# A change to a kernel

A Trainium2 kernel in Tile. Each change is traced through the code before it is run; then its result is given, and at the end why.

## The inputs

From the reference program:

~~~python
D_MODEL = 1024
BATCH = 1
SEQ = 1024
DEPTH = 1
CHUNK = 64
Q_BLOCK = 128
MLA_WIDTH = D_MODEL // 2
MLA_V_DIM = 64
MLA_HEADS = MLA_WIDTH // MLA_V_DIM
MLA_QK_NOPE = 64
MLA_QK_ROPE = 32
MLA_Q_RANK = D_MODEL // 4
MLA_KV_RANK = D_MODEL // 8
ROPE_THETA = 10000.0
GDN_WIDTH = D_MODEL // 4
GDN_HEAD_DIM = 64
GDN_HEADS = GDN_WIDTH // GDN_HEAD_DIM
GDN_CONV = 4
POOL_WIDTH = D_MODEL - MLA_WIDTH - GDN_WIDTH
POOL_WINDOWS = (2, 4, 8, 16)
POOL_GROUPS = 4
POOL_GROUP_DIM = POOL_WIDTH // POOL_GROUPS
MIX_WIDTH = MLA_WIDTH + GDN_WIDTH + POOL_WIDTH
IN_SIZES = (MLA_Q_RANK, MLA_KV_RANK, MLA_QK_ROPE, GDN_WIDTH, GDN_WIDTH, GDN_WIDTH, GDN_WIDTH, GDN_HEADS, GDN_HEADS, POOL_WIDTH)
IN_PROJ_DIM = sum(IN_SIZES)
N_GROUPS = 4
EXPERTS_PER_GROUP = 8
N_EXPERTS = N_GROUPS * EXPERTS_PER_GROUP
TOP_K = 2
EXPERT_FF = D_MODEL // 4
MOE_BLOCK = 128
DEEPNORM_ALPHA = (2 * DEPTH) ** 0.25
DEEPNORM_BETA = (8 * DEPTH) ** -0.25
LN_EPS = 1e-5
RMS_EPS = 1e-6
F32 = jnp.float32
def setup_inputs(seed=0):
    out = dict(first_inputs(seed))
    for name, value in second_inputs(seed + 1).items():
        if name != "x":
            out[name + "_2"] = value
    return out
def setup_inputs(seed=0):
    import zlib
    import numpy as np
    out = dict(_drawn_inputs(seed))
    spreads = {}
    factors = {'mla_q_norm': 8.0,
     'mla_kv_norm': 6.065,
     'gdn_out_norm': 3.46,
     'pool_scale': 3.654,
     'router_b_group': 8.0,
     'router_b_expert': 8.0,
     'ffn1_norm_2': 2.93,
     'mix_norm_2': 4.642,
     'na_rpb_2': 8.0,
     'ssm_lam_re_2': 64.0,
     'ssm_lam_im_2': 18.203,
     'ssm_log_dt_2': 18.929,
     'ssm_b_re_2': 35.968,
     'ssm_b_im_2': 37.375,
     'ssm_c_re_2': 35.597,
     'ssm_c_im_2': 35.936,
     'ssm_glu_b_2': 64.0,
     'ffn2_norm_2': 3.345,
     'ple_norm_2': 51.744}
    for name, (base, spread) in spreads.items():
        noise = np.random.default_rng([zlib.crc32(name.encode()), seed]).standard_normal(out[name].shape)
        drawn = base * np.exp(spread * noise) if base else spread * noise
        out[name] = __import__('jax').numpy.asarray(drawn.astype(out[name].dtype))
    for name, factor in factors.items():
        out[name] = (out[name] * factor).astype(out[name].dtype)
    return out
~~~

## The kernel

This version passes the check below. Parts that the changes do not touch are left out, as marked.

~~~python
import itertools
import math
from contextlib import ExitStack
import numpy as np
import concourse.bass as bass
import concourse.tile as tile
from concourse import mybir
from concourse._compat import with_exitstack
import concourse._compat as _compat
def _quiet(msg, *args, **kwargs):
    pass
_compat.warn_once_per_call_stack = _quiet
_compat.log.warn_once_per_call_stack = _quiet
F32 = mybir.dt.float32
F32R = mybir.dt.float32r
BF16 = mybir.dt.bfloat16
I32 = mybir.dt.int32
AF = mybir.ActivationFunctionType
ALU = mybir.AluOpType
AX = mybir.AxisListType
PSUM = bass.MemoryType.PSUM
DRAM = bass.MemoryType.DRAM
D = 1024
T = 1024
NH = 512
HEADS = 8
NEG = -1.0e30
ALPHA = 2.0 ** 0.25
LN_EPS = 1e-5
RMS_EPS = 1e-6
# ... lines 31 to 33 left out
    same = (p[:, None] // 64) == (p[None, :] // 64)
# ... lines 35 to 85 left out
VEC = {}
def _vec(name, width):
    VEC[name] = (sum(w for _, w in VEC.values()), width)
# ... lines 89 to 92 left out
NVEC = sum(w for _, w in VEC.values())
# ... lines 94 to 98 left out
    def put(name, a):
        s, w = VEC[name]
        v[:, s:s + w] = a
# ... lines 102 to 181 left out
    o["w2_out"] = ctile(np.asarray(x["w_out_2"])[0])
# ... lines 183 to 190 left out
def kernel_body(ctx: ExitStack, tc: tile.TileContext, I, C, out, taps=None, stop=99):
    nc = tc.nc
    taps = taps or {}
    sb = ctx.enter_context(tc.tile_pool(name="sb", bufs=1))
    pp = ctx.enter_context(tc.tile_pool(name="pp", bufs=1, space=PSUM))
    dr = ctx.enter_context(tc.tile_pool(name="dr", bufs=1, space=DRAM))
    def unit(tag, bufs):
        return lambda name="u", dt=F32: sb.tile([128, NH], dt, name=name, tag=tag, bufs=bufs)
    tA, tB, tC, tD, tE, tW = (unit(n, k) for n, k in (("A", 26), ("B", 16), ("C", 8), ("D", 10), ("E", 8), ("W", 12)))
    def raw(name="raw", cols=1024):
        return sb.tile([128, cols], F32, name=name, tag="raw", bufs=3)
    def tmp(name="tmp"):
        return sb.tile([128, NH], F32, name=name, tag="tmp", bufs=4)
    def tmpG(name="tmpG"):
        return sb.tile([128, NH], F32, name=name, tag="tmpG", bufs=2)
    def sub(name):
        return sb.tile([128, 1024], F32, name=name, tag="sub", bufs=2)
    def bank(tag, bufs):
        return lambda name="b": pp.tile([128, NH], F32, name=name, tag=tag, bufs=bufs)
    bkA, bkP, bkB = bank("bA", 3), bank("bP", 3), bank("bB", 2)
    def small(cols, name, dt=F32, bufs=2):
        return sb.tile([128, cols], dt, name=name, tag=f"s_{name}", bufs=bufs)
    def const(cols, name, dt=F32):
        return sb.tile([128, cols], dt, name=name)
    def late(cols, name):
        return sb.tile([128, cols], F32, name=name, tag="late", bufs=1)
    def tap(name, dst, src):
        if name in taps:
            nc.sync.dma_start(dst(taps[name]), src)
# ... lines 220 to 224 left out
    ident, run64, tot0, tot1, strict, lowerT, ropesel, before = (sqm(i) for i in range(8))
    ones = const(128, "ones")
    nc.vector.memset(ones, 1.0)
    def vec(name, j, w=1):
        s = VEC[name][0]
        return vecs[:, s + j:s + j + w]
    half = lambda h: slice(h * NH, (h + 1) * NH)
    def hilo(hi, lo, src):
        nc.scalar.copy(hi, src)
        nc.vector.tensor_sub(lo, src, hi.bitcast(F32))
    def mm3(ps, wh, wl, xh, xl, s, e):
        nc.tensor.matmul(ps, wh, xh, start=s, stop=False)
        nc.tensor.matmul(ps, wh, xl, start=False, stop=False)
        nc.tensor.matmul(ps, wl, xh, start=False, stop=e)
    class W2:
        def __init__(self, src, cols, alloc=None, eng=None, stage=None):
            r = (stage or raw)("raw")
            (eng or nc.sync).dma_start(r[:, :cols], src)
            self.parts = []
            for s in range(0, cols, NH):
                n = min(NH, cols - s)
                hi, lo = (alloc or tW)("wh", F32R), (alloc or tW)("wl", F32R)
                hilo(hi[:, :n], lo[:, :n], r[:, s:s + n])
                self.parts.append((hi, lo))
        def __call__(self, a, n):
            hi, lo = self.parts[a // NH]
            a %= NH
            return hi[:, a:a + n], lo[:, a:a + n]
    def rstd_rows(ps_ms, n, dim, eps):
        x = small(n, f"rx{n}", bufs=2 if n < 8 else 1)
        nc.vector.tensor_scalar(x, ps_ms, 1.0 / dim, eps, op0=ALU.mult, op1=ALU.add)
        s = small(n, f"rs{n}", bufs=2 if n < 8 else 1)
        nc.scalar.activation(s, x, AF.Sqrt)
        r = small(n, f"rr{n}", bufs=2 if n < 8 else 1)
        nc.vector.reciprocal(r, s)
        nc.vector.tensor_mul(s, r, r)
        nc.vector.tensor_mul(s, s, x)
        nc.vector.tensor_scalar(s, s, -0.5, 1.5, op0=ALU.mult, op1=ALU.add)
        nc.vector.tensor_mul(r, r, s)
        return r
    def sum_squares(srcs, bank):
        acc = tmp("acc")
        for i, s in enumerate(srcs):
            if i == 0:
                nc.scalar.activation(acc, s, AF.Square)
            else:
                t = tmp("sqt")
                nc.scalar.activation(t, s, AF.Square)
                nc.vector.tensor_add(acc, acc, t)
        for j in range(4):
            nc.tensor.matmul(bank[:, j:j + 1], acc[:, j * 128:(j + 1) * 128], ones[:, 0:1], start=True, stop=True)
    def bcast_rows(cols, bank):
        for j in range(4):
            nc.tensor.matmul(bank[:, j * 128:(j + 1) * 128], cols[:, j:j + 1].to_broadcast([128, 128]), ident,
                             start=True, stop=True)
    def rms_bcast(srcs, dim, alloc=bkA):
        b = alloc("ssq")
        sum_squares(srcs, b)
        r = rstd_rows(b[:, 0:4], 4, dim, RMS_EPS)
        b2 = alloc("rst")
        bcast_rows(r, b2)
        return b2
    cact = const(8, "cact")
    nc.scalar.activation(cact, vec("c", 0, 8), AF.Silu)
    def mod_sums(c0, alloc):
        acc = [alloc("macc") for _ in range(2)]
        for k in range(8):
            r = raw()
            nc.sync.dma_start(r, I["w_mod"][k * 128:(k + 1) * 128, c0:c0 + 1024])
            for s in range(2):
                if k == 0:
                    nc.vector.tensor_scalar_mul(acc[s], r[:, half(s)], cact[:, k:k + 1])
                else:
                    nc.vector.scalar_tensor_tensor(acc[s], r[:, half(s)], cact[:, k:k + 1], acc[s],
                                                   op0=ALU.mult, op1=ALU.add)
        return acc
    xt = {}
    def load_x(t, alloc=tB):
        a, b = alloc("x0"), alloc("x1")
        nc.scalar.dma_start(a, I["x"][t * 128:(t + 1) * 128, 0:512])
        nc.scalar.dma_start(b, I["x"][t * 128:(t + 1) * 128, 512:1024])
        return a, b
# ... lines 307 to 334 left out
    def proj_fm(j, h, w):
        b = bkA()
        for k in range(8):
            mm3(b, *w(k * 128, 128), *hT[k, h], k == 0, k == 7)
        return b
    def w_in_tile(j):
        return W2(I["w_in_fm"][j].rearrange("p k f -> p (k f)"), 1024)
# ... lines 342 to 413 left out
    yT = dr.tile([D, T], F32, name="yT")
    def store_yT(row, h, ps, scale=None, alloc=tmp):
        y = alloc("yo")
        if scale is None:
            nc.scalar.copy(y, ps)
        else:
            nc.scalar.mul(y, ps, scale)
        nc.sync.dma_start(yT[row * 128:(row + 1) * 128, half(h)], y)
        tap("yT", lambda a: a[row * 128:(row + 1) * 128, half(h)], y)
# ... lines 423 to 527 left out
        hi, lo = ckn[t // 4]
# ... lines 529 to 535 left out
    d_blk = dr.tile([3, 128, 1024], F32, name="d_blk")
    d_qk = dr.tile([8, 128, NH], F32, name="d_qk")
    d_kq = dr.tile([8, 128, NH], F32, name="d_kq")
    Am, m1 = {}, {}
    for t in range(8):
# ... lines 541 to 564 left out
        X, E = tA("X"), tA("E")
# ... lines 566 to 568 left out
        nc.scalar.activation(E, E, AF.Exp, scale=-1.0)
# ... lines 570 to 640 left out
    S, S_ = {}, late(512, "S")
# ... lines 642 to 706 left out
    SPLIT = {1: [1], 2: [2], 3: [3], 4: [4], 5: [3, 2], 6: [3, 3], 7: [4, 3], 8: [4, 4]}
    ym, hq, P_, cur = {}, {}, {}, {}
    def head_in(hd):
        w = W2(I["w_qk"][hd], 320)
        qT, kT = {}, {}
        for h in range(2):
# ... lines 713 to 721 left out
            kT[h] = kr[hd % 2, h]
            hilo(kT[h][0][0:64, :], kT[h][1][0:64, :], b[0:64, :])
        hq[hd] = qT, kT, small(8, "rsum")
    def scores(hd, qb):
# ... lines 726 to 729 left out
        for n in SPLIT[qb + 1]:
            b = bkA("sc")
            c = 0
            while c < n:
                kk = k0 + c
                m = min(n - c, 4 - kk % 4)
                kh, kl = (a[:, (kk % 4) * 128:(kk % 4 + m) * 128] for a in kT[kk // 4])
                mm3(b[:, c * 128:(c + m) * 128], qh, ql, kh, kl, True, kk + m < qb + 1)
                c += m
            k0 += n
            banks.append((b, n))
        b, n = banks[-1]
        nc.tensor.matmul(b[:, n * 128 - 64:n * 128], mrow[0:1, 0:128], mrow[0:1, 128:192], start=False, stop=True)
        mx = small(2, "mx", bufs=4)
        for i, (b, n) in enumerate(banks):
            nc.vector.tensor_reduce(mx[:, i:i + 1], b[:, 0:n * 128], axis=AX.X, op=ALU.max)
        if len(banks) == 2:
            nc.vector.tensor_max(mx[:, 0:1], mx[:, 0:1], mx[:, 1:2])
        nb = small(1, "nb", bufs=4)
        nc.vector.tensor_scalar_mul(nb, mx[:, 0:1], -scale)
        sm = small(2, "sm", bufs=4)
        P = []
        for i, (b, n) in enumerate(banks):
            p_ = tE("P")
            nc.scalar.activation(p_[:, 0:n * 128], b[:, 0:n * 128], AF.Exp, bias=nb, scale=scale, accum_out=sm[:, i:i + 1])
            P.append((p_, n))
        if len(banks) == 2:
            nc.vector.tensor_add(sm[:, 0:1], sm[:, 0:1], sm[:, 1:2])
        nc.vector.reciprocal(rsum[:, qb:qb + 1], sm[:, 0:1])
        P_[hd, qb] = P
    def weigh(hd, qb):
        kk = 0
        bo = cur["bo"]
        for i, (p_, n) in enumerate(P_.pop((hd, qb))):
            b = bkP("pt")
            for c in range(n):
                nc.tensor.transpose(b[:, c * 128:(c + 1) * 128], p_[:, c * 128:(c + 1) * 128], ident)
            pt = tE("PT")
            if (qb + i) % 2:
                nc.scalar.copy(pt[:, 0:n * 128], b[:, 0:n * 128])
# ... lines 770 to 775 left out
    def head_out(hd):
        bo, rsum = cur["bo"], hq.pop(hd)[2]
        if hd % 2 == 0:
            cur["ym"] = [tE("ym") for h in range(2)]
        ym = cur["ym"]
        for h in range(2):
# ... lines 782 to 790 left out
    modrows = dr.tile([4, 1024], F32, name="modrows")
    def mod_row(i):
        acc = sub("macc")
        for k in range(8):
            r = raw()
            nc.sync.dma_start(r, I["w_mod"][k * 128:(k + 1) * 128, 2048 + i * 1024:3072 + i * 1024])
            if k == 0:
                nc.vector.tensor_scalar_mul(acc, r, cact[:, k:k + 1])
            else:
                nc.vector.scalar_tensor_tensor(acc, r, cact[:, k:k + 1], acc, op0=ALU.mult, op1=ALU.add)
        bm = sub("bm")
        nc.sync.dma_start(bm[0:1, :], I["rows"][i:i + 1, :])
        for h in range(2):
# ... lines 804 to 809 left out
    LEAD = 1
# ... lines 811 to 827 left out
    def brow(src, i, alloc):
        if alloc is sub:
            a = sub("row")
            nc.scalar.dma_start(a, src[i:i + 1, :].to_broadcast([128, 1024]))
            return [a[:, half(h)] for h in range(2)]
        a = [alloc("row") for _ in range(2)]
        for h in range(2):
            nc.scalar.dma_start(a[h], src[i:i + 1, half(h)].to_broadcast([128, NH]))
        return a
    wo = [W2(I["w_out"][k * 128:(k + 1) * 128, :], 1024, (tW, tW, tW, tC, tC, tD, tD, tE)[k]) for k in range(8)]
    gt1, lg = brow(modrows, 0, sub), brow(I["rows"], 4, sub)
    sc2, sh2, lb = brow(modrows, 2, tE), brow(modrows, 1, tE), brow(I["rows"], 5, tA)
    yt = {}
    wr = late(288, "wr")
# ... lines 842 to 847 left out
    def layer_norm(r, g, b, outs):
        st = small(12, "st")
        for h in range(2):
            nc.vector.bn_stats(st[:, h * 6:(h + 1) * 6], r[h])
        mv = small(2, "mv")
        nc.vector.bn_aggr(mv, st.rearrange("p (h c) -> p h c", h=2))
        rs = rstd_rows(mv[:, 1:2], 1, 1.0, LN_EPS)
        for h in range(2):
            nc.vector.tensor_scalar(outs[h], r[h], mv[:, 0:1], rs, op0=ALU.subtract, op1=ALU.mult)
            nc.vector.tensor_mul(outs[h], outs[h], g[h])
            nc.gpsimd.tensor_add(outs[h], outs[h], b[h])
    h2d = [dr.tile([T, NH], F32, name=f"h2d{n}") for n in range(2)]
    r1d = [dr.tile([T, NH], F32, name=f"r1d{n}") for n in range(2)]
    bl = bkB("bl")
    def load_yt(h, ks):
        for k in ks:
            yt[k, h] = W2(yT[k * 128:(k + 1) * 128, half(h)], NH, tA)
    def load_xr(t):
        xr = raw("xr")
        nc.scalar.dma_start(xr, I["x"][t * 128:(t + 1) * 128, :])
        return xr
# ... lines 869 to 871 left out
    for t in range(8):
        xr = xr_next
        x1 = [tB("x1") for _ in range(2)]
        for n in range(2):
            b = bkA()
            for k in range(8):
                yh, yl = yt[k, t // 4]((t % 4) * 128, 128)
                mm3(b, yh, yl, *wo[k](n * NH, NH), k == 0, k == 7)
            u = tmp("u")
            nc.vector.tensor_mul(u, b, gt1[n])
            nc.vector.scalar_tensor_tensor(xr[:, half(n)], xr[:, half(n)], ALPHA, u, op0=ALU.mult, op1=ALU.add)
# ... lines 883 to 886 left out
        layer_norm([xr[:, half(h)] for h in range(2)], lg, lb, x1)
        h2 = [tD("h2") for _ in range(2)]
        for h in range(2):
            tap("x1", lambda a: a[t * 128:(t + 1) * 128, half(h)], x1[h])
# ... lines 891 to 896 left out
        for h in range(2):
            b = bkP()
            for k in range(4):
                nc.tensor.transpose(b[:, k * 128:(k + 1) * 128], h2[h][:, k * 128:(k + 1) * 128], ident)
            hT_ = tmp("h2T")
            nc.scalar.copy(hT_, b)
            for k in range(4):
# ... lines 904 to 908 left out
    pages, room = [], [0]
    def ctile(name, cols, dt=F32):
        if dt != F32:
            return const(cols, name, dt)
        if room[0] < cols:
            pages.append(tE("page"))
            room[0] = NH
        room[0] -= cols
        return pages[-1][:, NH - room[0] - cols:NH - room[0]]
    v3 = lambda a, n: a.rearrange("p (t c) -> p t c", t=8)
    V = nc.vector
    L = ctile("L", 288)
    V.tensor_add(v3(L, 36), v3(bl[:, 0:288], 36), br[:, None, :].to_broadcast([128, 8, 36]))
    L3 = v3(L, 36)
    def first_max(z, n, name):
        m, d, o, q = ctile(name + "m", 8), ctile(name + "d", 8 * n), ctile(name + "o", 8 * n), ctile(name + "q", 8)
        V.tensor_reduce(m, z, axis=AX.X, op=ALU.max)
        V.tensor_sub(v3(d, n), z, m[:, :, None].to_broadcast([128, 8, n]))
        V.tensor_scalar(o, d, 0.0, None, op0=ALU.is_equal)
        V.tensor_mul(v3(o, n), v3(o, n), desc8[:, None, 8 - n:8].to_broadcast([128, 8, n]))
        V.tensor_reduce(q, v3(o, n), axis=AX.X, op=ALU.max)
        V.tensor_tensor(v3(o, n), v3(o, n), q[:, :, None].to_broadcast([128, 8, n]), op=ALU.is_equal)
        return m, d, o
    _, gd, og = first_max(L3[:, :, 0:4], 4, "g")
    gp = ctile("gp", 8)
    nc.scalar.activation(gd, gd, AF.Exp)
    V.tensor_reduce(gp, v3(gd, 4), axis=AX.X, op=ALU.add)
# ... lines 936 to 942 left out
    m1_, _, o1 = first_max(v3(sel, 8), 8, "e")
    V.scalar_tensor_tensor(sel, o1, NEG, sel, op0=ALU.mult, op1=ALU.add)
    m2_, _, o2 = first_max(v3(sel, 8), 8, "f")
# ... lines 946 to 953 left out
    O = [tE(f"O{a}") for a in range(2)]
    for a, o in enumerate((o1, o2)):
        for g in range(4):
            V.tensor_mul(v3(O[a][:, 0:256], 32)[:, :, g * 8:(g + 1) * 8], v3(o, 8),
                         v3(og, 4)[:, :, g:g + 1].to_broadcast([128, 8, 8]))
    A_, Sx = tE("A_"), tE("Sx")
    V.tensor_add(A_[:, 0:256], O[0][:, 0:256], O[1][:, 0:256])
    V.memset(Sx[:, 0:32], 0.0)
# ... lines 962 to 971 left out
    V.tensor_scalar(xb, cnt, 128.0, None, op0=ALU.is_gt)
    for j in range(2, 8):
        V.scalar_tensor_tensor(xb, cnt, 128.0 * j, xb, op0=ALU.is_gt, op1=ALU.add)
    V.tensor_tensor_scan(xend, zero, xb, 0.0, op0=ALU.mult, op1=ALU.add)
# ... lines 976 to 980 left out
    for a in range(2):
        pm, p_, e_ = tE("pm"), ctile(f"pos{a}", 8), ctile(f"ex{a}", 8)
        sf, ov, xo = const(8, f"slotf{a}"), ctile(f"ov{a}", 8), ctile(f"xo{a}", 8)
        V.tensor_mul(pm[:, 0:256], O[a][:, 0:256], bp[:, 0:256])
# ... lines 985 to 989 left out
        V.scalar_tensor_tensor(xo, xo, 31.0, e_, op0=ALU.add, op1=ALU.subtract)
        V.tensor_scalar(ov, p_, 128.0, None, op0=ALU.is_ge)
        V.tensor_mul(xo, xo, ov)
        V.tensor_add(e_, e_, xo)
        V.scalar_tensor_tensor(sf, e_, 128.0, p_, op0=ALU.mult, op1=ALU.add)
        pos.append(p_)
        slotf.append(sf)
    bt = bkB("bt")
    for t in range(8):
        for a in range(2):
            R = tmp("R")
# ... lines 1001 to 1004 left out
    def slot_rows(ps, n, src, dst):
        f = small(n, f"sr{n}")
        V.tensor_scalar(src, ps, -1.0, 0.0, op0=ALU.add, op1=ALU.max)
        V.tensor_scalar(f, ps, 0.5, beyond, op0=ALU.is_lt, op1=ALU.mult)
        V.scalar_tensor_tensor(dst, ps, -1.0, f, op0=ALU.add, op1=ALU.add)
# ... lines 1010 to 1012 left out
    XMAX = 15
    gt2 = brow(modrows, 3, tE)
    def expert_block(rows, weights, dst, ws):
        xg = [tE("xg") for _ in range(2)]
        for n in range(2):
            nc.gpsimd.indirect_dma_start(out=xg[n], out_offset=None, in_=h2d[n],
                                         in_offset=bass.IndirectOffsetOnAxis(ap=rows, axis=0))
        wg, wu = weights("moe_w_gate", tA), weights("moe_w_up", tB)
        xT = []
        for h in range(2):
            b = bkB()
            for k in range(4):
                nc.tensor.transpose(b[:, k * 128:(k + 1) * 128], xg[h][:, k * 128:(k + 1) * 128], ident)
            hi, lo = tC("xTh", F32R), tC("xTl", F32R)
            hilo(hi, lo, b)
            xT.append((hi, lo))
        b = bkA()
        for i, w in enumerate((wg, wu)):
            for k in range(8):
                c = slice((k % 4) * 128, (k % 4 + 1) * 128)
                mm3(b[:, i * 256:(i + 1) * 256], xT[k // 4][0][:, c], xT[k // 4][1][:, c], *w[k // 4]((k % 4) * 256, 256),
                    k == 0, k == 7)
        a_ = tmp("a")
        nc.scalar.activation(a_[:, 0:256], b[:, 0:256], AF.Silu)
        V.tensor_mul(a_[:, 0:256], a_[:, 0:256], b[:, 256:512])
        wd = weights("moe_w_down", tW)
        b = bkB()
        for f in range(2):
            nc.tensor.transpose(b[:, f * 128:(f + 1) * 128], a_[:, f * 128:(f + 1) * 128], ident)
        ah, al = tD("ah", F32R), tD("al", F32R)
        hilo(ah[:, 0:256], al[:, 0:256], b[:, 0:256])
        for n in range(2):
            b = bkP()
            for f in range(2):
                c = slice(f * 128, (f + 1) * 128)
                mm3(b, ah[:, c], al[:, c], *wd[f](n * NH, NH), f == 0, f == 1)
            y = tD("y")
            V.scalar_tensor_tensor(y, b, ws, gt2[n], op0=ALU.mult, op1=ALU.mult)
            nc.gpsimd.indirect_dma_start(out=r1d[n], out_offset=bass.IndirectOffsetOnAxis(ap=dst, axis=0), in_=y,
                                         in_offset=None, bounds_check=T - 1, oob_is_err=False, compute_op=ALU.add)
    def expert_weights(e):
        return lambda n_, al: [W2(I[n_][bass.ds(e * 128, 128), i * 1024:(i + 1) * 1024], 1024, al, stage=next(stages))
                               for i in range(2)]
    stages = itertools.cycle((raw, sub, raw, sub, raw))
    for e in range(32):
        expert_block(table[:, e:e + 1], expert_weights(e), dest[:, e:e + 1], wslot[:, e:e + 1])
# ... lines 1059 to 1062 left out
    with tc.For_i(0, nc.values_load(nextra[0:1, 0:1], min_val=0, max_val=XMAX)) as ik:
        t_ = tmpG("xe")
        V.tensor_scalar(t_[:, 0:32], xend, kx, None, op0=ALU.is_le)
        V.tensor_reduce(xrow, t_[:, 0:32], axis=AX.X, op=ALU.add)
# ... lines 1067 to 1069 left out
        for t in range(8):
            for a in range(2):
                R = tmp("R")
# ... lines 1073 to 1082 left out
        expert_block(xrows, expert_weights(xe), xdest, xws)
    lg, lb = brow(I["rows"], 6, tE), brow(I["rows"], 7, tE)
    rT, hn1 = {}, []
    ms2 = const(16, "ms2")
    for h in range(2):
        x2 = {}
        for t in range(4 * h, 4 * h + 4):
            xr = raw("xr2")
            for n in range(2):
                (nc.sync, nc.scalar)[n].dma_start(xr[:, half(n)], r1d[n][t * 128:(t + 1) * 128, :])
            x2[t] = [tB("x2") for _ in range(2)]
            layer_norm([xr[:, half(n)] for n in range(2)], lg, lb, x2[t])
            for n in range(2):
# ... lines 1096 to 1100 left out
        bcast_rows(rstd_rows(ms, 4, D, RMS_EPS), rb)
        hn1.append([])
        for k in range(8):
            b = (bkA, bkP)[k % 2]()
            for t in range(4 * h, 4 * h + 4):
                nc.tensor.transpose(b[:, (t % 4) * 128:(t % 4 + 1) * 128], x2[t][k // 4][:, (k % 4) * 128:(k % 4 + 1) * 128], ident)
            rT[k, h] = (tC if k < 4 else tD)("rT")
            nc.scalar.copy(rT[k, h], b)
            t_ = tmp("hn")
            V.scalar_tensor_tensor(t_, rT[k, h], vec("ffn1", k), rb, op0=ALU.mult, op1=ALU.mult)
            al = tA if h * 16 + 2 * k < 26 else tE
            hi, lo = al("hnh", F32R), al("hnl", F32R)
            hilo(hi, lo, t_)
            hn1[h].append((hi, lo))
    if stop <= 4:
        return
    def norm_split(r, g, h):
        rb = rms_bcast([r[k, h] for k in range(8)], D, bkB)
        o = []
        for k in range(8):
            t_ = tmp("hn")
            V.scalar_tensor_tensor(t_, r[k, h], vec(g, k), rb, op0=ALU.mult, op1=ALU.mult)
            al = tA if h * 16 + 2 * k < 26 else tE
            hi, lo = al("hnh", F32R), al("hnl", F32R)
            hilo(hi, lo, t_)
            o.append((hi, lo))
        return o
    def w_rows(src, f, alloc=None):
        r = raw()
        nc.sync.dma_start(r, src[f * 128:(f + 1) * 128, :])
        if f % 2 == 0 and alloc is None:
            hi = sb.tile([128, 1024], F32R, name="wdh", tag="sub", bufs=2)
            lo = sb.tile([128, 1024], F32R, name="wdl", tag="sub", bufs=2)
            hilo(hi, lo, r[:, 0:1024])
            return lambda a: (hi[:, a:a + 128], lo[:, a:a + 128])
        t_ = [[al(nm, F32R) for al in ((alloc, alloc) if alloc else (tD, tE))] for nm in ("wdh", "wdl")]
        for i in range(2):
            hilo(t_[0][i], t_[1][i], r[:, half(i)])
        return lambda a: tuple(t_[j][a // NH][:, a % NH:a % NH + 128] for j in range(2))
    def feed_forward(i, r, actp, hn):
        name = f"ffn{i}"
        act = {}
        def weights(f, alloc=None):
            return [W2(I[name + c][f].rearrange("p k f -> p (k f)"), 1024, al) for c, al in (("_g", None), ("_u", alloc))]
        def gate_up(f, ws, h):
            bg, bu = bkA("bg"), bkA("bu")
            for b, w in zip((bg, bu), ws):
                for k in range(8):
                    mm3(b, *w(k * 128, 128), *hn[h][k], k == 0, k == 7)
            a_ = tmp("sg")
            nc.scalar.activation(a_, bg, AF.Silu)
            V.tensor_mul(a_, a_, bu)
            act[f, h] = (actp("ah", F32R), actp("al", F32R))
            hilo(*act[f, h], a_)
        def down(w, fs, hs=(0, 1)):
            for h in hs:
                for d in range(8):
                    b = bkP()
                    for n, f in enumerate(fs):
                        mm3(b, *w[n](d * 128), *act[f, h], n == 0, n == len(fs) - 1)
                    V.scalar_tensor_tensor(r[d, h], b, 0.5, r[d, h], op0=ALU.mult, op1=ALU.add)
        ws = weights(0), weights(1, lambda nm, dt: actp("ah", dt))
        for f, h in ((0, 0), (1, 0), (0, 1), (1, 1)):
            gate_up(f, ws[f], h)
        def rows(fs, alloc=None):
            return [w_rows(I[name + "_d"], f, alloc) for f in fs]
        for f in range(2, 22):
            ws = weights(f)
            for h in range(2):
                gate_up(f, ws, h)
            if f % 2 and f < 21:
                down(rows([f - 3, f - 2]), [f - 3, f - 2])
        last = [(fs, rows(fs, al)) for fs, al in (([18, 19], None), ([20, 21], tW))]
        for h in range(2):
            for fs, w in last:
                down(w, fs, (h,))
    feed_forward(1, rT, tB, hn1)
    if stop <= 5:
        for (k, h), r in rT.items():
            tap("h3T", lambda a: a[k * 128:(k + 1) * 128, half(h)], r)
        return
    class Pages:
        def __init__(self, alloc):
            self.alloc, self.room = alloc, 0
        def __call__(self, cols):
            if self.room < cols:
                self.page, self.room = self.alloc("page"), NH
            self.room -= cols
            return self.page[:, NH - self.room - cols:NH - self.room]
    TWO_PI = 2.0 * math.pi
    MAGIC = 12582912.0
    f32 = lambda v: float(np.float32(v))
    def dexp(pg, x):
        n, r, q, ni = pg(32), pg(32), pg(32), pg(32)
        V.tensor_scalar(r, x, -87.0, 88.0, op0=ALU.max, op1=ALU.min)
        V.tensor_scalar(n, r, 1.0 / math.log(2.0), None, op0=ALU.mult)
        V.tensor_scalar(n, n, MAGIC, None, op0=ALU.add)
        V.tensor_scalar(n, n, MAGIC, None, op0=ALU.subtract)
        V.scalar_tensor_tensor(r, n, -0.693359375, r, op0=ALU.mult, op1=ALU.add)
        V.scalar_tensor_tensor(r, n, 2.12194440e-4, r, op0=ALU.mult, op1=ALU.add)
        V.tensor_scalar(q, r, 1.0 / 5040.0, None, op0=ALU.mult)
        for c in (720.0, 120.0, 24.0, 6.0, 2.0, 1.0):
            V.scalar_tensor_tensor(q, q, 1.0 / c, r, op0=ALU.add, op1=ALU.mult)
        V.tensor_scalar(q, q, 1.0, None, op0=ALU.add)
        V.tensor_scalar(n, n, 127.0, None, op0=ALU.add)
        V.tensor_copy(ni.bitcast(I32), n)
        V.tensor_scalar(ni.bitcast(I32), ni.bitcast(I32), 23, None, op0=ALU.logical_shift_left)
        V.tensor_mul(q, q, ni)
        return q
    def reduce_angle(pg, b):
        n, r = pg(32), pg(32)
        V.tensor_scalar(n, b, 1.0 / TWO_PI, None, op0=ALU.mult)
        V.tensor_scalar(n, n, MAGIC, None, op0=ALU.add)
        V.tensor_scalar(n, n, MAGIC, None, op0=ALU.subtract)
        hi = 6.28125
        mid = f32(np.float32(np.round((TWO_PI - hi) * 2 ** 20) / 2 ** 20))
        lo = TWO_PI - hi - mid
        V.scalar_tensor_tensor(r, n, -hi, b, op0=ALU.mult, op1=ALU.add)
        V.scalar_tensor_tensor(r, n, -mid, r, op0=ALU.mult, op1=ALU.add)
        V.scalar_tensor_tensor(r, n, -lo, r, op0=ALU.mult, op1=ALU.add)
        return r
    PI_ = 3.1415925
    halfpi = const(1, "halfpi")
    V.memset(halfpi, math.pi / 2)
    def sincos(pg, b):
        r, s_, c_ = reduce_angle(pg, b), pg(32), pg(32)
        V.tensor_scalar(r, r, -PI_, PI_, op0=ALU.max, op1=ALU.min)
        nc.scalar.activation(s_, r, AF.Sin)
        nc.scalar.activation(c_, r, AF.Abs)
        nc.scalar.activation(c_, c_, AF.Sin, scale=-1.0, bias=halfpi)
        return r, s_, c_
    d_mi = dr.tile([8, 2, 128, NH], F32, name="d_mi")
    d_cr = dr.tile([8, 2, 128, NH], F32, name="d_cr")
    d_ph = dr.tile([8, 2, 128, NH], F32, name="d_ph")
    d_kd = dr.tile([32, 16, 15, 16], F32, name="d_kd")
    r8s = const(32, "r8s")
    def ssm_prepare():
        pg = Pages(tB)
        dt_ = dexp(pg, vec("log_dt", 0, 32))
        lr, li, a_, b_ = pg(32), vec("lam_im", 0, 32), pg(32), pg(32)
# ... lines 1241 to 1244 left out
        ang, sn, cn = sincos(pg, b_)
        PR, PIm = (tD(n_)[:, 0:288] for n_ in ("pow_re", "pow_im"))
        w_ = lambda a, j: a[:, j * 32:(j + 1) * 32]
        V.memset(w_(PR, 0), 1.0)
# ... lines 1249 to 1273 left out
        V.tensor_scalar(u, a_, 8.0, None, op0=ALU.mult)
        V.tensor_copy(r8s, dexp(pg, u))
        V.tensor_scalar(u, ang, 8.0, None, op0=ALU.mult)
# ... lines 1277 to 1279 left out
        for i in range(2):
            b, c = tD("ssmb"), tD("ssmc")
            nc.sync.dma_start(b, I["ssm_b"][i])
            nc.sync.dma_start(c, I["ssm_c"][i])
            Bt.append(b)
            Ct.append(c)
        n16 = lambda a: a.rearrange("p (n i) -> p n i", i=16)
        bc = lambda a: a[:, :, None].to_broadcast([128, 32, 16])
        Bb = [tD("bbar") for _ in range(2)]
        x_ = tmpG("x_")
        V.tensor_mul(n16(Bb[0]), n16(Bt[0]), bc(kre))
        V.tensor_mul(n16(x_), n16(Bt[1]), bc(kim))
# ... lines 1292 to 1296 left out
    def ssm_block(st, dirn, blk, kt):
        PR, PIm, Bb, Ct, _ = st
# ... lines 1299 to 1304 left out
        def cmul(re, im, a, b, pr, pi, neg):
            x_ = tmpG("x_")
            eng = nc.gpsimd
            eng.tensor_mul(v4(re), mt(a), pr)
            eng.tensor_mul(v4(x_), mt(b), pi)
            eng.tensor_sub(re, re, x_)
            eng.tensor_mul(v4(im), mt(a), pi)
            eng.tensor_mul(v4(x_), mt(b), pr)
            if neg:
                V.scalar_tensor_tensor(im, im, -1.0, x_, op0=ALU.mult, op1=ALU.subtract)
            else:
                V.tensor_add(im, im, x_)
        M = [tB("M") for _ in range(2)]
# ... lines 1318 to 1324 left out
        R = [tB("CR") for _ in range(2)]
# ... lines 1326 to 1334 left out
        for i in range(2):
            b = bkB()
            for j in range(4):
                nc.tensor.transpose(b[:, j * 128:(j + 1) * 128], M[i][:, j * 128:(j + 1) * 128], ident)
            m_ = tB("mi")
            nc.scalar.copy(m_, b)
            nc.sync.dma_start(d_mi[n, i], m_)
        cim = tmpG("cim")
        V.tensor_scalar(cim[:, 0:64], Ct[1][:, q0 * 16:(q0 + 4) * 16], -1.0, None, op0=ALU.mult)
        bb = (bkB("bk0"), bkB("bk1"))
        for j in range(4):
            for g in range(2):
                r = slice(g * 64, g * 64 + 64)
                o_ = bb[g][:, j * 16:(j + 1) * 16]
                nc.tensor.matmul(o_, M[0][r, j * 128:(j + 1) * 128], Ct[0][r, (q0 + j) * 16:(q0 + j + 1) * 16],
                                 start=True, stop=False)
                nc.tensor.matmul(o_, M[1][r, j * 128:(j + 1) * 128], cim[r, j * 16:(j + 1) * 16], start=False, stop=True)
        for g in range(2):
            k_ = kt.rearrange("p (n g o) -> p n g o", g=2, o=16)[:, blk * 4:blk * 4 + 4, g, :]
            V.tensor_copy(k_, bb[g][:, 0:64].rearrange("p (n o) -> p n o", o=16))
    def ssm_angles(turn, dirn, blk):
        q0, n = dirn * 16 + blk * 4, dirn * 4 + blk
        ph, pn = tB("ph"), tmpG("pn")
        v3_ = lambda a: a.rearrange("p (n c) -> p n c", n=4)
        V.tensor_mul(v3_(ph), iota[:, None, :].to_broadcast([128, 4, 128]), turn[:, q0:q0 + 4, None].to_broadcast([128, 4, 128]))
        V.tensor_scalar(pn, ph, MAGIC, None, op0=ALU.add)
        V.tensor_scalar(pn, pn, MAGIC, None, op0=ALU.subtract)
        V.tensor_sub(ph, ph, pn)
        nc.scalar.activation(pn, ph, AF.Abs)
        nc.scalar.activation(ph, ph, AF.Sin, scale=2.0 * PI_)
        nc.scalar.activation(pn, pn, AF.Sin, scale=-2.0 * PI_, bias=halfpi)
        nc.sync.dma_start(d_ph[n, 0], pn)
        nc.sync.dma_start(d_ph[n, 1], ph)
    def ssm_taps(kt):
        z = tmpG("lag0")
        nc.gpsimd.memset(z[96:128, :], 0.0)
        nc.sync.dma_start(z[112:128, :], kt[1][0:16, :])
        V.tensor_add(kt[0][96:128, :], kt[0][96:128, :], z[96:128, :])
        dd, ey = tmpG("dd"), small(16, "ey", bufs=1)
        nc.sync.dma_start(dd[96:128, :], I["ssm_d"][0:1, :].to_broadcast([32, NH]))
        nc.sync.dma_start(ey[96:128, :], C["eye16"])
        g3 = lambda a: a[96:128, :].rearrange("p (g o) -> p g o", o=16)
        V.tensor_mul(g3(dd), g3(dd), ey[96:128, None, :].to_broadcast([32, 32, 16]))
        V.tensor_add(kt[0][96:128, :], kt[0][96:128, :], dd[96:128, :])
        kd = d_kd.rearrange("g i l o -> l i g o")
        for s_ in range(8):
            src = kt[0][s_ * 16:(s_ + 1) * 16, :].rearrange("p (g o) -> p g o", o=16)
            nc.sync.dma_start(kd[s_], src)
            if s_:
                src = kt[1][s_ * 16:(s_ + 1) * 16, :].rearrange("p (g o) -> p g o", o=16)
                nc.sync.dma_start(kd[7 + s_], src)
    un = [norm_split(rT, "mix", h) for h in range(2)]
    r_d = dr.tile([D, T], F32, name="r_d")
    for (k, h), r in rT.items():
        nc.sync.dma_start(r_d[k * 128:(k + 1) * 128, half(h)], r)
        tap("h3T", lambda a: a[k * 128:(k + 1) * 128, half(h)], r)
    qk_d = dr.tile([1024, T], F32, name="qk_d")
    s_d = dr.tile([NH, 8, 128], F32, name="s_d")
    g_d = dr.tile([2048, T], F32, name="g_d")
    def proj2(src, j, h, w):
        b = bkA()
        for k in range(8):
            mm3(b, *w(k * 128, 128), *un[h][k], k == 0, k == 7)
        return b
    wv2 = [W2(I["w2_v"][k * 128:(k + 1) * 128, :], NH, tB) for k in range(8)]
    v2 = {}
    for t in range(8):
        b = bkA()
        c = slice((t % 4) * 128, (t % 4 + 1) * 128)
        for k in range(8):
            hi, lo = un[t // 4][k]
            mm3(b, hi[:, c], lo[:, c], *wv2[k](0, NH), k == 0, k == 7)
        v2[t] = tC("v2")
        nc.scalar.copy(v2[t], b)
    st = ssm_prepare()
    kt = [tD("taps") for _ in range(2)]
    blocks = [(dirn, blk) for dirn in range(2) for blk in range(4)]
    for dirn, blk in blocks:
        ssm_angles(st[4], dirn, blk)
    for j in range(4):
        w = W2(I["w2_s"][j].rearrange("p k f -> p (k f)"), 1024)
        for h in range(2):
            b = proj2("s", j, h, w)
            y = tmp("sp")
            nc.scalar.copy(y.rearrange("p (s c) -> p s c", s=8), b.rearrange("p (c s) -> p s c", s=8))
            nc.sync.dma_start(s_d[j * 128:(j + 1) * 128, :, h * 64:(h + 1) * 64], y.rearrange("p (s c) -> p s c", s=8))
    for j in range(8):
        dirn, blk = blocks[j]
        ssm_block(st, dirn, blk, kt[dirn])
        w = W2(I["w2_qk"][j].rearrange("p k f -> p (k f)"), 1024)
        for h in range(2):
            b = proj2("qk", j, h, w)
            y = tmp("qp")
            nc.scalar.copy(y, b)
            nc.sync.dma_start(qk_d[j * 128:(j + 1) * 128, half(h)], y)
    ssm_taps(kt)
    for j in range(16):
        w = W2(I["w2_gate"][j].rearrange("p k f -> p (k f)"), 1024)
        for h in range(2):
            b = proj2("g", j, h, w)
            y = tmp("gp")
            nc.scalar.activation(y, b, AF.Sigmoid)
            nc.sync.dma_start(g_d[j * 128:(j + 1) * 128, half(h)], y)
    s5T = dr.tile([NH, T], F32, name="s5T")
    g4 = lambda a: a.rearrange("p (n c) -> p n c", n=4)
    yq = {}
    for q in range(4):
        U, Tq = [], []
        for i in range(2):
            u_ = tA("U")
            src = s_d[(q * 8 + i * 4) * 16:(q * 8 + i * 4 + 4) * 16].rearrange("(g i) s c -> s i g c", i=16)
            for s_ in range(8):
                nc.sync.dma_start(g4(u_)[s_ * 16:(s_ + 1) * 16], src[s_])
            U.append(u_)
            t_ = tA("Tq")
            kd = d_kd[q * 8 + i * 4:q * 8 + i * 4 + 4].rearrange("g i l o -> i g (l o)")
            for s_ in range(8):
                nc.sync.dma_start(g4(t_)[s_ * 16:(s_ + 1) * 16], kd[:, :, s_ * 16:s_ * 16 + 128])
            Tq.append(t_)
        X = {}
        for dirn in range(2):
# ... lines 1456 to 1473 left out
            z = [tA("zre"), tA("zim")]
            x_ = tmpG("x_")
            V.tensor_mul(g4(z[0]), rev(bi[0]), g4(cs[0]))
            V.tensor_mul(g4(x_), rev(bi[1]), g4(cs[1]))
            V.tensor_add(z[0], z[0], x_)
            x_ = tmpG("x_")
            V.tensor_mul(g4(z[1]), rev(bi[1]), g4(cs[0]))
            V.tensor_mul(g4(x_), rev(bi[0]), g4(cs[1]))
# ... lines 1482 to 1488 left out
            for o_, p_, m_, op in ((xr_, 0, 1, ALU.subtract), (xi_, 1, 0, ALU.add)):
                x_, y_ = tmpG("x_"), tA("y_")
                nc.gpsimd.tensor_mul(x_, z[p_], cs[0])
                V.tensor_mul(y_, z[m_], cs[1])
# ... lines 1493 to 1498 left out
        by = (bkB("ye"), bkB("yo"))
# ... lines 1500 to 1517 left out
    naT = dr.tile([NH, T], F32, name="naT")
    cm = const(64, "cm")
    nc.scalar.dma_start(cm, C["colmask"])
    nm32, nm = tmp("nm32"), const(320, "nm", BF16)
    nc.scalar.dma_start(nm32[0:2, 0:320], C["namask"])
    V.tensor_copy(nm[0:2, :], nm32[0:2, 0:320])
    hq2, P2, cur2 = {}, {}, {}
    def na_head_in(hd):
        q_, kh_, kl_ = {}, {}, {}
        for nm_, row in (("q", hd * 64), ("k", 512 + hd * 64)):
            r = raw("na")
            for i in range(2):
                nc.sync.dma_start(r[i * 64:(i + 1) * 64, 0:T], qk_d[row:row + 64, :])
            for h in range(2):
                if nm_ == "q":
                    q_[h] = tB("qs", F32R)
                    nc.scalar.copy(q_[h], r[:, half(h)])
                    V.tensor_sub(q_[h][64:128, :], r[64:128, half(h)], q_[h][64:128, :].bitcast(F32))
                else:
                    kh_[h], kl_[h] = tB("kh", F32R), tB("kl", F32R)
                    hilo(kh_[h], kl_[h], r[:, half(h)])
        bt_ = sub("bt")
        nc.sync.dma_start(bt_, I["na_bt"][hd])
        b3 = bt_.rearrange("p (d c) -> p d c", d=16)
# ... lines 1542 to 1545 left out
    def na_scores(hd, i):
# ... lines 1547 to 1550 left out
        for n in ((3, 2) if mid else (4,)):
# ... lines 1552 to 1566 left out
            k0 += n
            banks.append((b, n))
        mx, nb, sm = small(2, "mx", bufs=4), small(1, "nb", bufs=4), small(2, "sm", bufs=4)
        P, off = [], NA_D0[i] * 64
        for j, (b, n) in enumerate(banks):
            p_ = tD("P2")
            V.scalar_tensor_tensor(p_[:, 0:n * 128], b[:, 0:n * 128], 0.125, bt_[:, off:off + n * 128],
                                   op0=ALU.mult, op1=ALU.add)
            V.tensor_reduce(mx[:, j:j + 1], p_[:, 0:n * 128], axis=AX.X, op=ALU.max)
            off += n * 128
            P.append((p_, n))
        if mid:
            V.tensor_max(mx[:, 0:1], mx[:, 0:1], mx[:, 1:2])
# ... lines 1580 to 1586 left out
    def na_weigh(hd, i):
        bo, kk = cur2["bo"], NA_K0[i]
        total, done = sum(n for _, n in P2[hd, i]), 0
        for j, (p_, n) in enumerate(P2.pop((hd, i))):
            b = bkP("pt")
            for c in range(n):
                nc.tensor.transpose(b[:, c * 128:(c + 1) * 128], p_[:, c * 128:(c + 1) * 128], ident)
            pt = tD("PT2")
            (nc.scalar.copy if (i + j) % 2 else V.tensor_copy)(pt[:, 0:n * 128], b[:, 0:n * 128])
            for c in range(n):
# ... lines 1597 to 1599 left out
    def na_head_out(hd):
        bo, rsum = cur2["bo"], hq2.pop(hd)[4]
        if hd % 2 == 0:
            cur2["ym"] = [tD("ym2") for h in range(2)]
        ym = cur2["ym"]
        for h in range(2):
# ... lines 1606 to 1608 left out
        if hd % 2 == 1:
            for h in range(2):
                b = bkP()
                for q in range(4):
                    nc.tensor.transpose(b[:, q * 128:(q + 1) * 128], ym[h][:, q * 128:(q + 1) * 128], ident)
                y = tmp("yo2")
                nc.scalar.copy(y, b)
                nc.sync.dma_start(naT[(hd // 2) * 128:(hd // 2 + 1) * 128, half(h)], y)
# ... lines 1617 to 1632 left out
    for q in range(4):
        for th in range(2):
# ... lines 1635 to 1639 left out
            ysp[q, th] = (tA("yh", F32R), tA("yl", F32R))
            hilo(*ysp[q, th], yf[q, th])
    for j in range(4):
        w = W2(I["glu_w"][j].rearrange("p k f -> p (k f)"), NH, tE)
        yn = raw("yn")
        for th in range(2):
            b = bkB()
            for q in range(4):
                mm3(b, *w(q * 128, 128), *ysp[q, th], q == 0, q == 3)
            sg = tmpG("sg")
            nc.scalar.activation(sg, b, AF.Sigmoid, bias=vec("glu_b", j))
            dst = yn[:, 0:T].rearrange("p (c s) -> p s c", s=8)[:, (4 if th == 0 else 0):(8 if th == 0 else 4)][:, ::-1]
            V.tensor_mul(dst, g4(sg), g4(yf[j, th]))
        nc.sync.dma_start(s5T[j * 128:(j + 1) * 128, :], yn[:, 0:T])
        tap("s5T", lambda a: a[j * 128:(j + 1) * 128, :], yn[:, 0:T])
    nas = {}
    for k in range(4):
        nas["a", k] = W2(naT[k * 128:(k + 1) * 128, :], T, tB)
        nas["s", k] = W2(s5T[k * 128:(k + 1) * 128, :], T, tC if k < 2 else tD)
    ms = {}
    for d in range(8):
        wa = W2(I["w_attn_out"][d].rearrange("p k f -> p (k f)"), NH)
        ws = W2(I["w_ssm_out"][d].rearrange("p k f -> p (k f)"), NH)
        gr = {}
        for i, br_ in enumerate("as"):
            gr[br_] = raw("gr")
            nc.scalar.dma_start(gr[br_][:, 0:T], g_d[i * 1024 + d * 128:i * 1024 + (d + 1) * 128, :])
        for h in range(2):
            m_, x_ = tmp("m"), tmp("m2")
            for br_, w, o_ in (("a", wa, m_), ("s", ws, x_)):
                b = bkA()
                for k in range(4):
                    mm3(b, *w(k * 128, 128), *nas[br_, k](h * NH, NH), k == 0, k == 3)
                V.tensor_mul(o_, b, gr[br_][:, half(h)])
            V.tensor_add(m_, m_, x_)
            al = tA if h * 16 + 2 * d < 26 else tE
            ms[d, h] = (al("mh", F32R), al("ml", F32R))
            hilo(*ms[d, h], m_)
    r2 = {}
    def mix_out(d, h, w, rr):
        b = bkP()
        for k in range(8):
            mm3(b, *w(k * 128, 128), *ms[k, h], k == 0, k == 7)
        r2[d, h] = tB("r2")
        V.tensor_add(r2[d, h], rr[h], b)
        tap("h4T", lambda a: a[d * 128:(d + 1) * 128, half(h)], r2[d, h])
    def mix_in(d):
        w = W2(I["w2_out"][d].rearrange("p k f -> p (k f)"), 1024)
        rr = [tmpG("rr") for _ in range(2)] if d < 5 else [tmp("rr") for _ in range(2)]
        for h in range(2):
            nc.scalar.dma_start(rr[h], r_d[d * 128:(d + 1) * 128, half(h)])
        return w, rr
    for d in range(5):
        m = mix_in(d)
        for h in range(2):
            mix_out(d, h, *m)
    m = [mix_in(d) for d in range(5, 7)]
    m.append((W2(I["w2_out"][7].rearrange("p k f -> p (k f)"), 1024), [sub("rr") for _ in range(1)]))
    nc.scalar.dma_start(m[2][1][0], r_d[896:1024, :])
    m[2] = (m[2][0], [m[2][1][0][:, half(h)] for h in range(2)])
    for h in range(2):
        for d in range(5, 8):
            mix_out(d, h, *m[d - 5])
    if stop <= 6:
        return
    feed_forward(2, r2, lambda name, dt: (tC if name == "ah" else tD)(name, dt), [norm_split(r2, "ffn2", h) for h in range(2)])
    if stop <= 7:
        for (k, h), r in r2.items():
            tap("h5T", lambda a: a[k * 128:(k + 1) * 128, half(h)], r)
        return
    pT = [W2(I["pT"][k * 128:(k + 1) * 128, :], T, tE) for k in range(2)]
    pj = {}
    for d in range(8):
        w = W2(I["ple_w_proj"][d].rearrange("p k f -> p (k f)"), 256)
        for h in range(2):
            b = bkA()
            for k in range(2):
                mm3(b, *w(k * 128, 128), *pT[k](h * NH, NH), k == 0, k == 1)
            pj[d, h] = (tC if d < 4 else tD)("pj")
            nc.scalar.copy(pj[d, h], b)
    hn = [norm_split(r2, "ple", h) for h in range(2)]
    def ple_gate(d, h, w):
        b = bkA()
        for k in range(8):
            mm3(b, *w(k * 128, 128), *hn[h][k], k == 0, k == 7)
        g_ = tmp("pg")
        nc.scalar.activation(g_, b, AF.Sigmoid)
        V.tensor_mul(g_, g_, pj[d, h])
        V.tensor_add(r2[d, h], r2[d, h], g_)
    ple_w = lambda d: W2(I["ple_w_gate"][d].rearrange("p k f -> p (k f)"), 1024)
    ws = [ple_w(d) for d in range(3)]
    for h in range(2):
        for d in range(3):
            ple_gate(d, h, ws[d])
    for d in range(3, 8):
        w = ple_w(d)
        for h in range(2):
            ple_gate(d, h, w)
    fn = brow(I["rows"], 8, sub)
    for t in range(8):
        c = slice((t % 4) * 128, (t % 4 + 1) * 128)
        ps = []
        ssq = small(2, "ssq2")
        for n in range(2):
            b = (bkP, bkB)[n]()
            for k in range(4):
                nc.tensor.transpose(b[:, k * 128:(k + 1) * 128], r2[4 * n + k, t // 4][:, c], ident)
            s_ = tmpG("sq")
            nc.scalar.activation(s_, b, AF.Square, accum_out=ssq[:, n:n + 1])
            ps.append(b)
        V.tensor_add(ssq[:, 0:1], ssq[:, 0:1], ssq[:, 1:2])
        rs = rstd_rows(ssq[:, 0:1], 1, D, RMS_EPS)
        o_ = raw("out")
        for n in range(2):
            V.scalar_tensor_tensor(o_[:, half(n)], ps[n], rs, fn[n], op0=ALU.mult, op1=ALU.mult)
        nc.sync.dma_start(out[0, t * 128:(t + 1) * 128, :], o_[:, 0:D])
def kernel(**inputs):
    import concourse.bacc as _bacc
    from concourse.bass_utils import run_bass_kernel_spmd as _run
    nc = _bacc.Bacc("TRN2", target_bir_lowering=False, num_devices=1)
    arrays = {"in_" + k: a for k, a in lay_out(inputs).items()}
    arrays.update({"const_" + k: a for k, a in shape_constants().items()})
    ap = {k: nc.dram_tensor(k, a.shape, mybir.dt.from_np(a.dtype), kind="ExternalInput").ap()
          for k, a in arrays.items()}
    out = nc.dram_tensor("out_0_dram", (1, T, D), F32, kind="ExternalOutput").ap()
# ... lines 1765 to 1770 left out
~~~

## The check

Each version is built for the chip and then run in the instruction-level simulator with its race detector on. The run must end, and the outputs must be finite and agree with the reference within bounds. A version can fail by a data race, a semaphore race, a deadlock, NaN or inf, wrong values, a read of memory that it has not written, or a refusal by the build. The simulator fills memory that was never written with NaN and refuses most reads of bytes that still belong to an earlier tile. Tile gives a tile its slot at its first write; tiles of one tag take their slots in the order in which the code first writes them, while other ready work may be reordered; a deadlock over slots is found when the kernel is built. The race detector takes semaphore waits and drains, with what follows from them, as order. Queue order serves between TensorE's matmuls and transposes, except in the row-tile case below; on another engine it does not order a compute instruction's write after an earlier compute instruction's read, whatever the distance. It also counts as data races, when nothing orders them, two engines on one PSUM bank and 32-partition quadrant, reads included; two matmuls from different row tiles of one tiling mode into one bank and quadrant; and two Pool instructions in which different Q7 cores both read or both write the same 16 partitions, the cores being counted from each operand's start partition. A wait on an engine's compute instruction covers its earlier compute instructions. Most reads of SBUF or PSUM bytes last written under another tensor's name are refused, padding included.

## Change 1, to the kernel above

~~~diff
--- before.py
+++ after.py
@@ -1137,7 +1137,7 @@
         for i in range(2):
             hilo(t_[0][i], t_[1][i], r[:, half(i)])
         return lambda a: tuple(t_[j][a // NH][:, a % NH:a % NH + 128] for j in range(2))
-    def feed_forward(i, r, actp, hn):
+    def feed_forward(i, r, actp, hn, after):
         name = f"ffn{i}"
         act = {}
         def weights(f, alloc=None):
@@ -1174,7 +1174,9 @@
         for h in range(2):
             for fs, w in last:
                 down(w, fs, (h,))
-    feed_forward(1, rT, tB, hn1)
+            after(h)
+    un = []
+    feed_forward(1, rT, tB, hn1, lambda h: un.append(norm_split(rT, "mix", h)))
     if stop <= 5:
         for (k, h), r in rT.items():
             tap("h3T", lambda a: a[k * 128:(k + 1) * 128, half(h)], r)
@@ -1383,7 +1385,6 @@
             if s_:
                 src = kt[1][s_ * 16:(s_ + 1) * 16, :].rearrange("p (g o) -> p g o", o=16)
                 nc.sync.dma_start(kd[7 + s_], src)
-    un = [norm_split(rT, "mix", h) for h in range(2)]
     r_d = dr.tile([D, T], F32, name="r_d")
     for (k, h), r in rT.items():
         nc.sync.dma_start(r_d[k * 128:(k + 1) * 128, half(h)], r)
@@ -1681,47 +1682,49 @@
         for k in range(8):
             mm3(b, *w(k * 128, 128), *ms[k, h], k == 0, k == 7)
         r2[d, h] = tB("r2")
-        V.tensor_add(r2[d, h], rr[h], b)
+        V.tensor_add(r2[d, h], rr, b)
         tap("h4T", lambda a: a[d * 128:(d + 1) * 128, half(h)], r2[d, h])
-    def mix_in(d):
-        w = W2(I["w2_out"][d].rearrange("p k f -> p (k f)"), 1024)
-        rr = [tmpG("rr") for _ in range(2)] if d < 5 else [tmp("rr") for _ in range(2)]
-        for h in range(2):
-            nc.scalar.dma_start(rr[h], r_d[d * 128:(d + 1) * 128, half(h)])
-        return w, rr
-    for d in range(5):
-        m = mix_in(d)
-        for h in range(2):
-            mix_out(d, h, *m)
-    m = [mix_in(d) for d in range(5, 7)]
-    m.append((W2(I["w2_out"][7].rearrange("p k f -> p (k f)"), 1024), [sub("rr") for _ in range(1)]))
-    nc.scalar.dma_start(m[2][1][0], r_d[896:1024, :])
-    m[2] = (m[2][0], [m[2][1][0][:, half(h)] for h in range(2)])
+    hn2, hn3 = [], []
     for h in range(2):
-        for d in range(5, 8):
-            mix_out(d, h, *m[d - 5])
+        for d in range(8):
+            w = W2(I["w2_out"][d].rearrange("p k f -> p (k f)"), 1024)
+            rr = tmpG("rr")
+            nc.scalar.dma_start(rr, r_d[d * 128:(d + 1) * 128, half(h)])
+            mix_out(d, h, w, rr)
+        hn2.append(norm_split(r2, "ffn2", h))
     if stop <= 6:
         return
-    feed_forward(2, r2, lambda name, dt: (tC if name == "ah" else tD)(name, dt), [norm_split(r2, "ffn2", h) for h in range(2)])
+    feed_forward(2, r2, lambda name, dt: (tC if name == "ah" else tD)(name, dt), hn2,
+                 lambda h: hn3.append(norm_split(r2, "ple", h)))
     if stop <= 7:
         for (k, h), r in r2.items():
             tap("h5T", lambda a: a[k * 128:(k + 1) * 128, half(h)], r)
         return
-    pT = [W2(I["pT"][k * 128:(k + 1) * 128, :], T, tE) for k in range(2)]
+    pT = []
+    for k in range(2):
+        r = raw("pT")
+        nc.sync.dma_start(r[:, 0:T], I["pT"][k * 128:(k + 1) * 128, :])
+        if k == 0:
+            hi, lo = (sb.tile([128, T], F32R, name=n_, tag="sub", bufs=2) for n_ in ("ph", "pl"))
+            hilo(hi, lo, r[:, 0:T])
+            pT.append([(hi[:, half(h)], lo[:, half(h)]) for h in range(2)])
+        else:
+            pT.append([(al("ph", F32R), al("pl", F32R)) for al in (tD, tE)])
+            for h in range(2):
+                hilo(*pT[1][h], r[:, half(h)])
     pj = {}
     for d in range(8):
         w = W2(I["ple_w_proj"][d].rearrange("p k f -> p (k f)"), 256)
         for h in range(2):
             b = bkA()
             for k in range(2):
-                mm3(b, *w(k * 128, 128), *pT[k](h * NH, NH), k == 0, k == 1)
+                mm3(b, *w(k * 128, 128), *pT[k][h], k == 0, k == 1)
             pj[d, h] = (tC if d < 4 else tD)("pj")
             nc.scalar.copy(pj[d, h], b)
-    hn = [norm_split(r2, "ple", h) for h in range(2)]
     def ple_gate(d, h, w):
         b = bkA()
         for k in range(8):
-            mm3(b, *w(k * 128, 128), *hn[h][k], k == 0, k == 7)
+            mm3(b, *w(k * 128, 128), *hn3[h][k], k == 0, k == 7)
         g_ = tmp("pg")
         nc.scalar.activation(g_, b, AF.Sigmoid)
         V.tensor_mul(g_, g_, pj[d, h])
~~~

### Trace

1. The diff, hunk by hunk.
 - `feed_forward` gains a parameter `after`, called as `after(h)` once per half in the closing loop.
 - Call 1 passes a lambda that appends `norm_split(rT, "mix", h)` to `un`; tags A, E, tmp, bB and the four-column smalls.
 - The old `un = [...]` before `r_d` goes.
 - `mix_out` takes one `rr` tile. The mix loop is now h outer, d inner, with one `tmpG` per step and no `sub` or `tmp`; `norm_split(r2, "ffn2", h)` closes each half.
 - Call 2 passes `hn2` and fills `hn3` with the "ple" norm.
 - `pT` moves from eight E tiles to two `sub`, two D and two E tiles; its index becomes `pT[k][h]`.
 - The later `hn` goes and `ple_gate` reads `hn3`.

2. Does `after(0)` see final values of `rT[k,0]`? In the loop, `down` runs at f = 3, 5, ..., 19 on blocks [0,1], [2,3], ..., [16,17] for both halves. The closing loop runs `down(w, fs, (h,))` for [18,19] and [20,21], each over d = 0..7, and only then `after(h)`. For h = 0 all 22 blocks are in. The second trip's `down` writes only `r[d,1]`, so it alters nothing that `un[0]` was made from. The values are those of the old place.

3. Are there A slots for `un` while `down` of half 1 is still to come? The tag has 26. `hn1` holds 16 A tiles for h = 0 (h*16+2k runs 0 to 14), 10 for h = 1 (k = 0..4), and 6 of E. The last readers are `gate_up(21, ws, 0)` and `gate_up(21, ws, 1)`, both written before the closing loop. `un[0]` takes 16 A, `un[1]` takes 10 A and 6 E. E has 8: the other two hold the halves of row block 19, read by `down` and not needed by `un`. 26 and 8, as before the move.

4. Could `after(0)` hold something that `down` for half 1 needs? `down` allocates only `bkP`; its weights in sub, D, E and W (8 of 12) are already written by `rows`. `norm_split` takes `bkB` twice: "ssq", finished with after `rstd_rows`, and "rst", read until the eighth `scalar_tensor_tensor`. Neither feed-forward phase uses bB otherwise. `tmp` has 4: `acc` with one `sqt` at a time, then `hn`, each ended by its `hilo`. No cycle arises.

5. Names: `un = []` stands before the call, and the lambda runs during it. `norm_split` is defined above `feed_forward`. Between the old and new places only definitions, DRAM tiles, `r8s` and `halfpi` occur, with no A or E tile. `un.append` runs h = 0, then 1, so `un[h][k]` in `proj2` is indexed properly.

6. The mix loop: does `hn2[0]` fit beside `ms[d,1]`? `ms` fills A with 16 tiles of half 0 and 10 of half 1, plus 6 E of half 1. After `mix_out(7, 0, ...)` the 16 of half 0 have no reader left. `norm_split(r2, "ffn2", 0)` needs exactly 16 A: 10 + 16 = 26. It is an exact fit with no spare.

7. The `ms` tiles were written alternately by half (d0h0, d0h1, d1h0, ...). If slots went round strictly in turn, the third `hn2[0]` tile would wait for `ms[0,1]`, which is read only later. Is a slot bound to its turn? The allocator takes any slot from the free pool. The passing `feed_forward` also shows it: six E tiles of `hn1` live throughout while `w_rows` renews the other two E slots time after time. So the 16 freed slots serve, and the question closes.

8. Second half: `mix_out(d, 1)` for d = 0..7 frees 10 A and 6 E, and `hn2[1]` takes 10 A and 6 E. `r2` takes 16 B in all, the slots of `nas["a", k]` (4 k x 4 tiles), whose readers ended with the `ms` loop. W2 of 1024 columns takes 4 of 12 W per step. `rr` takes one of two `tmpG`, freed by `V.tensor_add(r2[d, h], rr, b)`, which reads one SBUF and one PSUM input as before. `w2_out[d]` is now loaded twice, with the same data. `r_d` rows `d*128` and `half(h)` are written from `rT` earlier; d = 7 gives rows 896 to 1023.

9. `feed_forward(2, ...)`: B holds `r2`, A and E hold `hn2`, C the `ah` tiles, D 8 `al` tiles plus 2 of `w_rows`. The hook takes A as in step 3, after `gate_up(21, ws, h)`. `hn3` ends up with 26 A and 6 E. `r2[d,h]` is final at each hook by the count of step 2, and `ple_gate` adds to `r2` only afterwards.

10. `pT` beside the now earlier `hn3`: eight E tiles would not fit, but only two are asked. For k = 0, `ph` and `pl` use both `sub` slots, last held by row block 18 and freed by its final `down`. For k = 1, `for al in (tD, tE)` gives two D and two E. E: 6 + 2 = 8. D: `pj` for d = 4..7 takes 8, plus 2 makes 10. C: `pj` for d = 0..3 takes 8. The `al`/`ah` tiles and row block 19 of the second feed-forward are all read by then. `fn = brow(..., sub)` takes one sub slot after the last `pT[0]` read.

11. Are the bytes written and shapes legal? `hilo(hi, lo, r[:, 0:T])` writes all 1024 columns in F32R, as `w_rows` does for its wide pair; `hilo(*pT[1][h], r[:, half(h)])` writes each 512-wide tile. `pT[k][h]` is a (high, low) pair, 128 by 512, so `mm3` still streams 512 columns into one 2 KiB bank, the per-matmul limit in the Trainium skill's PSUM page. The sum over k is in the old order.

12. PSUM order: `b2` is written by `bcast_rows` on TensorE and read by VectorE through tracked tiles, in bB banks apart from the bP banks of `down`. Two live tiles do not share a bank, so no new bank conflict appears. No per-partition space is added: every tile uses an existing tag at its existing maximum of 1024 F32 columns for sub and 512 for D and E.

13. Left-out lines touched: none of the changed reads rests on one; the `vec` columns "mix", "ffn2" and "ple" were read before. The riskiest access is the writing of `hn2[0]` into A while ten `ms[d,1]` tiles live, closed by `al = tA if h * 16 + 2 * d < 26 else tE` and its 16 + 10 count; next is the exact E and D fill in the `pT` line. The version is expected to pass.

Verdict before the run: it passes the check (chance of passing: 93 in 100).

### Result

The version passed the check.

## Why change 1 passed

A near version deadlocked:

~~~text
DeadlockException: Deadlock detected!
Tile wh_30567 (needed by I-30569, InstTensorCopy from kernel.py::233) is waiting for a slot of tag 'E' of pool 'sb' (bufs=8); all of that tag's slots are held by hnh_30545, hnh_30551, hnh_30557, hnl_30546, hnl_30552, hnl_30558, wh_30563, wl_30564.
Tile raw_30749 (needed by I-30750, InstDMACopy from kernel.py::242) is waiting for a slot of tag 'raw' (without tag= or offset=, a tile's tag is its name) of pool 'sb' (bufs=3); all of that tag's slots are held by raw_30561, raw_30571, raw_30725.
[cut]
~~~

From that version to this one:

~~~diff
--- before.py
+++ after.py
@@ -1701,5 +1701,16 @@
             tap("h5T", lambda a: a[k * 128:(k + 1) * 128, half(h)], r)
         return
-    pT = [W2(I["pT"][k * 128:(k + 1) * 128, :], T, tE) for k in range(2)]
+    pT = []
+    for k in range(2):
+        r = raw("pT")
+        nc.sync.dma_start(r[:, 0:T], I["pT"][k * 128:(k + 1) * 128, :])
+        if k == 0:
+            hi, lo = (sb.tile([128, T], F32R, name=n_, tag="sub", bufs=2) for n_ in ("ph", "pl"))
+            hilo(hi, lo, r[:, 0:T])
+            pT.append([(hi[:, half(h)], lo[:, half(h)]) for h in range(2)])
+        else:
+            pT.append([(al("ph", F32R), al("pl", F32R)) for al in (tD, tE)])
+            for h in range(2):
+                hilo(*pT[1][h], r[:, half(h)])
     pj = {}
     for d in range(8):
@@ -1708,5 +1719,5 @@
             b = bkA()
             for k in range(2):
-                mm3(b, *w(k * 128, 128), *pT[k](h * NH, NH), k == 0, k == 1)
+                mm3(b, *w(k * 128, 128), *pT[k][h], k == 0, k == 1)
             pj[d, h] = (tC if d < 4 else tD)("pj")
             nc.scalar.copy(pj[d, h], b)
~~~

The tightest place is tag E (8 slots) around `pT`. The hook `lambda h: hn3.append(norm_split(r2, "ple", h))` now fills `hn3` before `pT` is written. By `al = tA if h * 16 + 2 * k < 26 else tE`, its half 1 puts k = 5, 6, 7 in E: six tiles, held until `ple_gate`, which needs `pj` and hence `pT`.

In the near version, `W2(..., T, tE)` asks four E tiles for each k. Its message shows this exactly: three `hnh`, three `hnl`, `wh_30563` and `wl_30564` hold E, and `wh_30567` waits. That is the second half of the first `W2`; no slot can free, because the holders' last readers depend on the waiting tile. `raw_30749` waits behind it.

This version puts `ph` and `pl` of k = 0 in the two `sub` slots, and `for al in (tD, tE)` takes two D and two E for k = 1. E is then 6 + 2 = 8, D is 2 + 8 (`pj`, d = 4..7) = 10, C is 8.

The rule, from the code and the message, is that live tiles of one tag cannot exceed `bufs`, and a holder whose last reader depends on the waiting tile cannot let go while that tile waits. Another exact fit, `hn2[0]` beside `ms[d,1]`, is 16 + 10 = 26 in A.

On a chip. No chip run of this version is shown, and a pass in the simulator leaves that open.

The trace in hindsight. The forecast was right. Step 10 decided it: E is 6 + 2 = 8, and the eight E tiles of the old `pT` would not fit; the near version's message confirms both counts. Step 3 has a false detail: "the other two hold the halves of row block 19". The list `(tD, tE)` gives each of `wdh` and `wdl` one D and one E tile, so the two E tiles are the high and low parts of the second half only; the first half is in D. The count of two stands. The pass settles the doubt of step 7 over slot turns for this build, and the exact fit of step 6. No step leaned on a left-out line.

To carry over. When a norm is computed earlier, so that its tiles live across later allocations, recount every shared tag at that point, and check that enough of its slots are free or have a holder whose last reader does not depend on the tile that waits.
